# A change to a kernel

A Trainium2 kernel in raw Bass. Each change is traced through the code before it is run; then its result is given, and at the end why.

## The inputs

From the reference program:

~~~python
D_MODEL = 1024
BATCH = 1
SEQ = 2048
DEPTH = 1
D_MIX = D_MODEL
DN_WIDTH = D_MIX // 2
DN_HEADS = 4
DN_HEAD_DIM = DN_WIDTH // DN_HEADS
DN_CONV = 4
DN_CHUNK = 64
CF_WIDTH = D_MIX - DN_WIDTH
CF_KERNEL = 31
IN_COLS = 4 * DN_WIDTH + 2 * DN_HEADS + 2 * CF_WIDTH
N_GROUPS = 8
EXPERTS_PER_GROUP = 8
N_EXPERTS = N_GROUPS * EXPERTS_PER_GROUP
TOP_K = 2
D_EXPERT = D_MODEL // 2
MOE_BLOCK = 128
EPS = 1e-6
N_MOD = 6
kernel_name = "hybrid_deltanet_conformer_hmoe_block"
F32 = jnp.float32
_drawn_inputs = setup_inputs
def setup_inputs(seed: int = 0) -> dict:
    key = jax.random.key(seed)
    ks = jax.random.split(key, 32)
    L, D = DEPTH, D_MODEL
    nrm = lambda k, shape, s: jax.random.normal(k, shape, F32) * s
    gain = lambda k, shape: 1.0 + 0.02 * jax.random.normal(k, shape, F32)
    dt = jnp.exp(jax.random.uniform(ks[7], (L, DN_HEADS), F32) * (math.log(0.1) - math.log(1e-3)) + math.log(1e-3))
    return {
        "x": nrm(ks[0], (BATCH, SEQ, D), 1.0),
        "c": nrm(ks[1], (BATCH, D), 1.0),
        "w_ada": nrm(ks[2], (L, D, N_MOD * D), 0.5 * D ** -0.5),
        "b_ada": nrm(ks[3], (L, N_MOD * D), 0.02),
        "norm_pre_mix": gain(ks[4], (L, D)),
        "norm_post_mix": gain(ks[5], (L, D)),
        "w_in": nrm(ks[6], (L, D, IN_COLS), D ** -0.5),
        "dn_conv_w": nrm(ks[8], (L, DN_CONV, 3 * DN_WIDTH), DN_CONV ** -0.5),
        "dn_a_log": jnp.log(jax.random.uniform(ks[9], (L, DN_HEADS), F32, 1.0, 16.0)),
        "dn_dt_bias": dt + jnp.log(-jnp.expm1(-dt)),
        "dn_norm_w": gain(ks[10], (L, DN_HEAD_DIM)),
        "cf_pw1_b": nrm(ks[11], (L, 2 * CF_WIDTH), 0.02),
        "cf_dw_w": nrm(ks[12], (L, CF_KERNEL, CF_WIDTH), CF_KERNEL ** -0.5),
        "cf_dw_b": nrm(ks[13], (L, CF_WIDTH), 0.02),
        "cf_ln_w": gain(ks[14], (L, CF_WIDTH)),
        "cf_ln_b": nrm(ks[15], (L, CF_WIDTH), 0.02),
        "w_out": nrm(ks[16], (L, D_MIX, D), D_MIX ** -0.5),
        "norm_pre_ffn": gain(ks[17], (L, D)),
        "norm_post_ffn": gain(ks[18], (L, D)),
        "w_router_group": nrm(ks[19], (L, D, N_GROUPS), D ** -0.5),
        "b_router_group": nrm(ks[20], (L, N_GROUPS), 0.01),
        "w_router_expert": nrm(ks[21], (L, D, N_EXPERTS), D ** -0.5),
        "b_router_expert": nrm(ks[22], (L, N_EXPERTS), 0.01),
        "w_gate": nrm(ks[23], (L, N_EXPERTS, D, D_EXPERT), D ** -0.5),
        "w_up": nrm(ks[24], (L, N_EXPERTS, D, D_EXPERT), D ** -0.5),
        "w_down": nrm(ks[25], (L, N_EXPERTS, D_EXPERT, D), D_EXPERT ** -0.5),
    }
def setup_inputs(seed=0):
    import zlib
    import numpy as np
    out = dict(_drawn_inputs(seed))
    spreads = {}
    factors = {'cf_ln_b': 2.693, 'norm_post_ffn': 8.0, 'b_router_expert': 2.887}
    for name, (base, spread) in spreads.items():
        noise = np.random.default_rng([zlib.crc32(name.encode()), seed]).standard_normal(out[name].shape)
        drawn = base * np.exp(spread * noise) if base else spread * noise
        out[name] = __import__('jax').numpy.asarray(drawn.astype(out[name].dtype))
    for name, factor in factors.items():
        out[name] = (out[name] * factor).astype(out[name].dtype)
    return out
~~~

## The kernel

This version passes the check below. Parts that the changes do not touch are left out, as marked.

~~~python
import itertools
from contextlib import ExitStack
import numpy as np
import concourse.bass as bass
from concourse import mybir
from concourse.alu_op_type import AluOpType as ALU
P = 128
SEQ, D = 2048, 1024
NCH = SEQ // P
KD = D // P
HEADS, HD = 4, 128
DNW = HEADS * HD
CFW = D - DNW
# ... lines 14 to 20 left out
NG, EPG = 8, 8
NE = NG * EPG
NR = NG + NE
# ... lines 24 to 26 left out
ROOT_D = float(D) ** 0.5
# ... lines 28 to 40 left out
INV = LEVELS - 1
FREED = INV - 1
# ... lines 43 to 48 stand in the diff
FREE_ROW = 1 << 14
BUSY_TABLE, BUSY_FIRST, BUSY_ROWS, BUSY_LAST = 8, 5, 1, 10
SCRATCH = "Internal"
WIN_COLS, WOUT_COLS, LATE_COLS = KD * IN_COLS, KD * D, 2 * QKVG * P + KD * P
# ... lines 53 to 65 left out
C_ID, C_UI, C_US, C_LS, C_ONE, C_LV = 0, 1, 2, 3, 4, 5
C_MATS = 5 + LEVELS
R_ADA, R_NPM, R_NPF = 0, 6 * D, 7 * D
R_DNN = 8 * D
R_ALOG, R_DT, R_RB = R_DNN + HD, R_DNN + HD + HEADS, R_DNN + HD + 2 * HEADS
R_COLS = R_RB + NR
# ... lines 72 to 76 left out
def rows(side):
# ... lines 78 to 89 left out
def over_cols(ap, n):
    return ap.unsqueeze(2).to_broadcast([ap.shape[0], ap.shape[1], n])
def over_heads(ap, n):
    return ap.unsqueeze(1).to_broadcast([ap.shape[0], n, ap.shape[1]])
def build_mixer(nc, t, r, dram):
    sems = []
    with ExitStack() as own:
        def sb(name, shape, dt=F32):
            return own.enter_context(nc.sbuf_tensor(name, shape, dt))
# ... lines 99 to 101 left out
        xin = t.scratch[:, 0:D]
        junk = sb("junk", [P, D], BF16)
        hT = t.scratch[:, D:2 * D].rearrange("p (k c) -> p k c", k=KD)
        pre = t.scratch[:, 2 * D:].rearrange("p (g c) -> p g c", g=QKVG)
# ... lines 106 to 111 left out
        h2n = sb("h2n", [P, D])
        sq = cv[:, 0:HEADS, :]
        x1 = sb("x1", [P, D])
# ... lines 115 to 145 left out
        lgs = sb("lgs", [P, NR])
        adab = sb("ada_bias", [P, 4 * KD])
        cact, selc = sb("c_act", [P, KD]), sb("tile_rows", [P, 1])
        wa = [t.wout[:, 4 * u:4 * u + 4, :].rearrange("p a (b c) -> p (a b) c", c=512) for u in range(2)]
# ... lines 150 to 155 stand in the diff
        pj = [ps("pj0_ps", [P, 4, P]), ps("pj1_ps", [P, 4, P])]
        misc = ps("misc_ps", [P, 512])
# ... lines 158 to 160 left out
        pjf = [bank[:].rearrange("p a b -> p (a b)") for bank in pj]
        wideT = wide[:].rearrange("p (k c) -> p k c", k=KD)
        ada_part, ada_sum = wide[:, 0:512], wide[:, 512:1024]
        e_cn, e_col, e_rows, e_ids = pjf[1][:, 0:NE], pjf[1][0:NE, NE:NE + 1], pjf[1][:, P:P + 2 * NE], pjf[1][0:1, 2 * P:2 * P + 2]
        m_ssq, m_gate = misc[:, 0:8], misc[:, 8:16]
        m_mean, m_lnr, m_lg, m_var = misc[:, 128:256], misc[:, 256:384], misc[:, 384:384 + NR], misc[:, 40:41]
# ... lines 167 to 170 left out
        (cfa_evac, cfb_evac, q_evac, k_evac, v_evac, z_evac) = map(sem, (
            "cfa_evac", "cfb_evac", "q_evac", "k_evac", "v_evac", "z_evac"))
# ... lines 173 to 204 left out
        ONCE = {name: (signal, n + 1) for signal, names in (
            (vector_once, ("bias_cleared", "selc_set", "masks_placed", "masks_set", "adab_set", "params_set", "scale1_0", "scale1_1",
                           "scale2_0", "scale2_1", "router_set", "early_tot", "picked", "first_ready", "h2T_late")),
            (tensor_once, ("adab_ps", "shift_ps", "early_ps", "picked_ps")), (scalar_once, ("c_silu", "decay_exp")))
            for n, name in enumerate(names)}
        wa_in = [sem(f"w_ada_in{n}") for n in range(ADA_FIRST)]
        win_in = [sem(f"w_in_in{n}") for n in range(6)]
        wout_in = [sem("w_out_in0"), sem("w_out_in1")]
        ada_ps, part_read, sum_ps, sum_read, g2_out = map(sem, (
            "ada_ps", "ada_part_read", "ada_sum_ps", "ada_sum_read", "g2_out"))
# ... lines 215 to 226 left out
        ITEMS = ((COL_CFA, 1, cfa_ps, v_evac, 0), (COL_CFB, 0, cfb_ps, z_evac, 0),
                 (0, 1, q_ps, cfa_evac, 1), (DNW, 0, k_ps, cfb_evac, 1), (2 * DNW, 1, v_ps, q_evac, 1))
        def slot_of(n):
            return n if n < ADA_FIRST else n % 2
        block = own.enter_context(nc.Block())
        @block.sync
        def _(sp):
# ... lines 234 to 242 left out
            def stores(i):
# ... lines 244 to 246 left out
                sp.dma_start(chunk(h2d, i), h2n[:]).then_inc(h2n_out, 16)
# ... lines 248 to 251 left out
            def load_ada(n):
                u = slot_of(n)
                if n >= ADA_FIRST:
                    sp.wait_ge(ada_ps, n - 3 if n < ADA_FIRST + 2 else n - 1)
                sp.dma_start(wa[u], dram["w_ada"].rearrange("(k p) n -> p k n", p=P)[
                    :, :, n * 512:(n + 1) * 512]).then_inc(wa_in[u], 16)
# ... lines 258 to 260 left out
            for n in range(ADA_FIRST):
                load_ada(n)
            for n, (first, last) in enumerate(WIN_PARTS):
                if n == 4:
                    load_x(1)
                    sp.wait_ge(ada_ps, 3)
# ... lines 267 to 279 stand in the diff
                stores(i)
            sp.wait_ge(lg_out, 16 * EARLY)
# ... lines 282 to 287 stand in the diff
            stores(NCH - 2)
            load_xr(NCH - 1)
            sp.wait_ge(o_ss, NCH)
# ... lines 291 to 310 stand in the diff
                for k in range(KD):
                    col = k % (P // PT) * PT
                    mm = pe.matmul(ada_part[col:col + PT, :], cact[:, k:k + 1].to_broadcast([P, PT]), wa[u][:, k, :],
                                   start=(k < P // PT), stop=(k >= P // PT and not (biased and col == 0)))
                if biased:
                    pe.wait_ge(bias_in, 16)
                    mm = pe.matmul(ada_part[0:PT, :], ident[:, n:n + 1].to_broadcast([P, PT]), bias, start=False, stop=True)
                mm.then_inc(ada_ps, 1)
            def ada_total(n):
                pe.wait_ge(part_read, n + 1)
                pe.wait_ge(sum_read, n)
                pe.wait_ge(*ONCE["selc_set"])
                pe.wait_ge(*ONCE["adab_set"])
                m, u = n // 2, n % 2
                if m < 2:
                    for k in range(4):
                        mm = pe.matmul(ada_sum[:, k:k + 1], pb[u][:, k * P:(k + 1) * P], selc[:], start=True, stop=True)
                elif m in (3, 4):
                    for k in range(KD):
                        mm = pe.matmul(ada_sum[rows(u), k:k + 1], pb[u].rearrange("p (q k) -> p k q", k=KD)[:, k, :],
                                       selc[:], start=True, stop=True)
                else:
                    mm = pe.matmul(ada_sum, selc[:].to_broadcast([P, P]), pb[u], start=True, stop=True)
                mm.then_inc(sum_ps, 1)
            def front_transposes(j):
                pe.wait_ge(xn_ready, j + 1)
                pe.wait_ge(v_evac, j)
                pe.wait_ge(z_evac, j)
# ... lines 339 to 341 left out
            def project(j, first, last):
                for g in range(first, last):
                    col, bank, written, reader, same = ITEMS[g // 4]
# ... lines 345 to 350 left out
                    for k in range(KD):
                        mm = pe.matmul(pj[bank][:, g % 4, :], t.win[:, k, col + (g % 4) * P:col + (g % 4 + 1) * P],
# ... lines 353 to 355 left out
            def project_z(j, part):
# ... lines 357 to 359 left out
                for k in range(KD):
                    mm = pe.matmul(pjf[part][:, 0:ZH], hT[:, k, :], t.win[:, k, COL_Z + part * ZH:COL_Z + (part + 1) * ZH],
# ... lines 362 to 364 left out
            def decays(j):
# ... lines 366 to 369 left out
                pe.matmul(m_gate[:, 4:8], t.cst[:, C_ONE, :], g4, start=True, stop=True).then_inc(gates_ps, 1)
# ... lines 371 to 393 left out
            def ln_mean(i):
                pe.wait_ge(csum_ready, i + 1)
                pe.wait_ge(ssn_ready, i + 1)
                pe.matmul(m_mean, t.cst[:, C_ONE, :], csum, start=True, stop=True).then_inc(mean_ps, 1)
            def ln_var(i):
                pe.wait_ge(vsum_ready, i + 1)
                pe.matmul(m_var, lnsq[:, 0, :], t.cst[:, C_ONE, 0:1], start=True, stop=True).then_inc(var_ps, 1)
            def ln_spread(i):
                pe.wait_ge(lnd_ready, i + 1)
                pe.matmul(m_lnr, t.cst[:, C_ONE, :], lnd, start=True, stop=True).then_inc(lnr_ps, 1)
# ... lines 404 to 463 left out
            def last_elimination(i):
# ... lines 465 to 468 left out
                for h, half in in_turns(l, l + 1):
                    bank, slot = placed(l, l + 1)[h, half]
                    pe.matmul(b56[rows(half), bank, slot * BK:(slot + 1) * BK], N_of(l, h, half), V_of(l, h, half),
                              start=True, stop=True)
                for h, half in in_turns(l, l + 1):
# ... lines 474 to 476 left out
                    mm = pe.matmul(b56[rows(half), bank, (2 + slot) * BK:(3 + slot) * BK], V_of(l, h, half),
                                   N_of(l, h, half), start=True, stop=True)
                mm.then_inc(el_ps, 1)
            def last_p(i):
                pe.wait_ge(dn_ready, (i + 1) * INV)
                pe.sem_inc(inverse_step, 1)
                for h in range(HEADS):
                    mm = pe.matmul(b56[rows(1), 0, h * BK:(h + 1) * BK], KX[rows(0), h, :],
                                   DN[rows(0), h // 2, (h % 2) * BK:(h % 2 + 1) * BK], start=True, stop=True)
                mm.then_inc(p6_ps, 1)
            def last_n(i):
                pe.wait_ge(p6_ready, i + 1)
                pe.sem_inc(inverse_step, 1)
                for h in range(HEADS):
                    mm = pe.matmul(b56[rows(0), 1, h * BK:(h + 1) * BK], P6[rows(1), h, :], M[rows(1), h, BK:P],
# ... lines 492 to 523 left out
                    pe.matmul(wide[:, half * 512:(half + 1) * 512], mixT[:, k, :],
                              t.wout[:, k, half * 512:(half + 1) * 512], start=(k == HEADS), stop=False)
            def project_out(i, first, last):
# ... lines 527 to 538 stand in the diff
                                       t.wout[:, k, half * 512:(half + 1) * 512], start=(k == HEADS), stop=(k == HEADS - 1))
                if not first:
                    mm.then_inc(mix_ps, 1)
# ... lines 542 to 547 left out
            def router(i, lns, rows_T=mixT):
                pe.wait_ge(h2T_ready, i + 1)
                pe.wait_ge(cfn_ready, lns)
                for k in range(KD):
                    if isinstance(i, int) and i == NCH - 1 and k == KD // 2:
                        pe.wait_ge(*ONCE["h2T_late"])
                    mm = pe.matmul(m_lg, rows_T[:, k, :], t.wr[:, k, :], start=(k == 0), stop=(k == KD - 1))
                mm.then_inc(lg_ps, 1)
            def router_transposes_aside(i):
                pe.wait_ge(x1_ready, i + 1)
                pe.wait_ge(z_evac, NCH)
                hv = x1[:].rearrange("p (q k) -> p k q", k=KD)
                for k in range(KD):
                    mm = pe.transpose(pj[k // 4][:, k % 4, :], hv[:, k, :], ident)
                mm.then_inc(h2T_ps, 1)
            def shift_logits():
                pe.wait_ge(sum_read, ADA)
                for k in range(KD):
                    mm = pe.matmul(ada_sum[:, 0:NR], t.B2[:, k:k + 1].to_broadcast([P, P]), t.wr[:, k, :], start=(k == 0), stop=(k == KD - 1))
                mm.then_inc(tensor_once, 1)
# ... lines 568 to 574 stand in the diff
                j = i + 1
                if not (isinstance(i, int) and i == 0):
                    keys(i)
                ada_turn(i, 7)
                if front:
                    project(j, 0, 4)
                ada_turn(i, 8)
                if front:
                    project(j, 4, 6)
                scores(i)
                if front:
# ... lines 586 to 591 left out
                ada_turn(i, 9)
                queries_on_state(i)
                if front:
                    project(j, 8, 10)
                done = 10
                for l, groups in enumerate(BESIDE):
                    if l < INV - 1:
# ... lines 599 to 606 stand in the diff
                        ln_spread(i)
                    if front:
# ... lines 609 to 615 left out
                if front:
                    project(j, 18, 19)
                last_n(i)
                if front:
                    project(j, 19, 20)
                new_values(i)
                if front:
                    project_z(j, 0)
                state_and_output(i)
                if front:
# ... lines 626 to 631 left out
                if front:
                    decays(j)
            def filled(n, wide_cols=False):
                for _ in range(n):
                    if wide_cols:
# ... lines 637 to 642 stand in the diff
                pe.matmul(e_cn, t.cst[:, C_ONE, :], t.c.tot, start=True, stop=True)
                pe.matmul(e_col, t.c.tot, t.cst[:, C_ONE, 0:1], start=True, stop=True).then_inc(tensor_once, 1)
            def first_rows():
                pe.wait_ge(*ONCE["picked"])
                for n in range(2):
                    pe.matmul(e_rows[:, n * NE:(n + 1) * NE], first_at[0:NE, n:n + 1].to_broadcast([NE, P]),
                              t.cst[0:NE, C_ID, 0:NE], start=True, stop=True)
                pe.wait_ge(early_in, 80)
                pe.matmul(e_ids, t.iop[0:NE, :], first_at[0:NE, :], start=True, stop=True).then_inc(tensor_once, 1)
# ... lines 652 to 672 stand in the diff
                ln_spread(i)
                last_elimination(i)
# ... lines 675 to 687 left out
                filled(4)
# ... lines 689 to 692 left out
            pe.matmul(ada_sum[:, 0:2 * KD], barow, ident[0:2 * KD, 0:2 * KD], start=True, stop=True).then_inc(tensor_once, 1)
# ... lines 694 to 722 left out
        def _(act):
# ... lines 724 to 748 left out
            def front_qkv(j, n, written, evac):
# ... lines 750 to 753 left out
                act.copy(pre[:, 4 * n:4 * n + 4, DNT - 1:], bank[:]).then_inc(evac, 1)
            def front_z(j):
# ... lines 756 to 761 left out
                act.copy(bar, pjf[1][:, DNW - ZH:ZH]).then_inc(z_evac, 1)
# ... lines 763 to 783 left out
            def key_squares(i):
                act.wait_ge(kr_ps, i + 1)
                act.wait_ge(dS_ps, i)
                act.copy(krow[:], b5[:]).then_inc(k_copied, 1)
# ... lines 788 to 805 left out
            def first_evac(i):
                act.wait_ge(d0_ps, i + 1)
                act.copy(DN0[:, :, 0:BK], b5[:, 0:2, :].rearrange("p a (b c) -> p (a b) c", b=2)).then_inc(d0_ready, 1)
            def level_evac(i, l):
                act.wait_ge(el_ps, i * INV + l + 1)
                if l < INV - 1:
                    act.wait_ge(v_ready, i * FREED + l + 1)
                    ins = act.copy(DN[:], b56[:, :, 0:4 * BK])
                else:
                    act.wait_ge(vn_ps, i)
                    act.copy(DN[rows(0), :, 0:2 * BK], b56[rows(0), :, 2 * BK:4 * BK])
                    act.copy(M[rows(0), :, 0:BK].rearrange("p (b s) c -> p b s c", b=2),
                             b56[rows(0), :, 0:2 * BK].rearrange("p b (s c) -> p b s c", s=2))
                    for bank in range(2):
                        ins = act.copy(M[rows(1), 2 * (1 - bank):2 * (2 - bank), BK:P],
                                       b56[rows(1), bank, 0:2 * BK].rearrange("p (s c) -> p s c", s=2))
                ins.then_inc(dn_ready, 1)
            def last_p_evac(i):
                act.wait_ge(p6_ps, i + 1)
                act.wait_ge(n6_ps, i)
                act.activation(P6[rows(1), :, :], b5[rows(1), 0:2, :].rearrange("p a (b c) -> p (a b) c", b=2),
                               ACT.Copy, scale=-1.0).then_inc(p6_ready, 1)
            def last_n_evac(i):
                act.wait_ge(n6_ps, i + 1)
                act.copy(M[rows(0), :, BK:P], b6[rows(0), 0:2, :].rearrange("p a (b c) -> p (a b) c", b=2)).then_inc(m_ready, 1)
            def values_evac(i):
                act.wait_ge(vn_ps, i + 1)
                act.copy(xv[:], b7[:]).then_inc(vn_ready, 1)
            def heads(i):
                act.wait_ge(oT_ps, i + 1)
                act.copy(mixT[:, 0:HEADS, :], b7[:]).then_inc(oT_ready, 1)
# ... lines 837 to 853 left out
            def h2_aside(i, first, last):
                act.wait_ge(h2T_ps, i + 1)
                act.wait_ge(glu_done, NCH)
                act.wait_ge(z_ready, NCH)
                for k in range(first, last):
# ... lines 859 to 872 stand in the diff
                level_evac(i, 5)
                last_p_evac(i)
# ... lines 875 to 884 left out
            def ada_evac(n):
                act.wait_ge(ada_ps, n + 1)
                if n > 1:
                    act.wait_ge(sum_ps, n - 1)
                act.copy(pb[n % 2], ada_part).then_inc(part_read, 1)
            def ada_turn(i, n):
                if isinstance(i, int) and i == 0:
                    ada_evac(n)
            def turn(i, before, front, ahead):
                j = i + 1
                key_squares(i)
                ada_turn(i, 6)
                ada_turn(i, 7)
                ada_turn(i, 8)
# ... lines 899 to 901 left out
                if front:
# ... lines 903 to 905 left out
                ln_square(i)
                ada_turn(i, 9)
# ... lines 908 to 916 stand in the diff
                level_evac(i, 3)
                ln_act(i, 0, 2)
                level_evac(i, 4)
                ln_act(i, 2, CFG)
                if front:
# ... lines 922 to 927 left out
                if front:
                    front_qkv(j, 2, v_ps, v_evac)
                values_evac(i)
                if front:
                    front_z(j)
                if front:
                    front_gates(j)
                heads(i)
                if front:
# ... lines 937 to 939 left out
                if front:
                    front_decays(j)
            def row(a, n):
                return dram["rows"][:, a:a + n].to_broadcast([P, n])
            act.dma_start(barow, dram["rows"][0, R_ADA:R_ADA + 2 * D].rearrange("(k p) -> k p", p=P)).then_inc(rows_in, 16)
            for n in range(2):
                act.dma_start(adab[:, (2 + n) * KD:(3 + n) * KD], dram["rows"][0, R_ADA + (3 + n) * D:R_ADA + (4 + n) * D].rearrange(
# ... lines 947 to 949 left out
            act.dma_start(t.rbias[:], row(R_RB, NR)).then_inc(rows_in, 16)
            act.wait_ge(*ONCE["bias_cleared"])
            act.dma_start(bias[0:ADA, :], dram["rows"][0, R_ADA:R_ADA + 6 * D].rearrange("(n c) -> n c", n=ADA)).then_inc(bias_in, 16)
            act.wait_ge(params_in, 32)
            act.activation(cact[:], t.chp[:, CH_C:CH_C + KD], ACT.Silu).then_inc(scalar_once, 1)
# ... lines 955 to 960 left out
            act.wait_ge(sum_read, 3)
            front_hT(0, 0, KD // 2)
            ada_evac(3)
            act.wait_ge(sum_read, ADA_FIRST)
            front_hT(0, KD // 2, KD)
            act.dma_start(t.G1[:], row(R_NPM, D)).then_inc(late_in, 16)
            act.dma_start(t.wr[:], dram["w_r"]).then_inc(late_in, 16)
            act.wait_ge(*ONCE["params_set"])
            front_glu_a(0)
            front_glu_b(0)
# ... lines 971 to 976 stand in the diff
            ada_evac(4)
            front_gates(0)
            front_hT(1)
# ... lines 980 to 987 stand in the diff
            last_turn(NCH - 1)
        @block.gpsimd
        def _(pool):
# ... lines 991 to 998 left out
            def front_z(j):
                pool.wait_ge(z_evac, j + 1)
# ... lines 1001 to 1055 left out
            def ln_rstd(i):
# ... lines 1057 to 1060 left out
                pool.tensor_tensor(lnd, ident, lnr[:].to_broadcast([P, P]), ALU.mult).then_inc(lnd_ready, 1)
# ... lines 1062 to 1081 left out
            pool.wait_ge(*ONCE["masks_set"])
# ... lines 1083 to 1116 left out
            pool.wait_ge(*ONCE["params_set"])
# ... lines 1118 to 1127 left out
        def _(dve):
# ... lines 1129 to 1145 left out
            def cf_rounds(j, first, last):
                for r in range(first, last):
                    if r == 0:
                        dve.wait_ge(glu_done, j + 1)
                        dve.wait_ge(mean_ps, j)
                        dve.wait_ge(xc_ready, j)
                    else:
                        dve.wait_ge(cf_tap, j * CFT + r)
                    for g in range(CFG):
                        w = t.chp[:, CH_CFW + g * CFT + r:CH_CFW + g * CFT + r + 1]
                        src = cfpre[:, g, r:r + P]
                        if r == 0:
                            ins = dve.tensor_scalar(cvf[:, g, :], src, w, t.chp[:, CH_DWB + g:CH_DWB + g + 1],
                                                    ALU.mult, ALU.add)
                        else:
                            ins = dve.scalar_tensor_tensor(cvf[:, g, :], src, w, cvf[:, g, :], ALU.mult, ALU.add)
                    ins.then_inc(cf_tap, 1)
# ... lines 1163 to 1180 left out
            def front_ba(j):
                dve.wait_ge(z_evac, j + 1)
# ... lines 1183 to 1245 left out
            def level_v(i, l):
                dve.wait_ge(el_ps, i * INV + l)
                dve.tensor_tensor(V[:].rearrange("p (b s) c -> p b s c", b=2),
                                  b56[:, :, 4 * BK:6 * BK].rearrange("p b (s c) -> p b s c", s=2),
                                  t.cst[:, C_LV + l, 0:BK].unsqueeze(1).unsqueeze(1).to_broadcast([P, 2, 2, BK]),
# ... lines 1251 to 1270 left out
            def post_scaled(i):
                dve.wait_ge(mix_ss, i + 1)
                dve.wait_ge(h2n_out, 16 * i)
                dve.tensor_tensor(h2n[:], wide[:], t.G1[:], ALU.mult).then_inc(mix_normed, 1)
            def post_added(i):
# ... lines 1276 to 1278 left out
                dve.scalar_tensor_tensor(x1[:], h2n[:], rs1, x1[:], ALU.mult, ALU.add).then_inc(x1_ready, 1)
# ... lines 1280 to 1282 left out
            def h2(i, rstd=rs2):
                dve.wait_ge(x1_rstd, i + 1)
                dve.wait_ge(x1_ready, i + 1)
                dve.tensor_scalar(h2n[:], x1[:], rstd, ROOT_D, ALU.mult, ALU.mult).then_inc(h2n_ready, 1)
            def router_parts():
                dve.wait_ge(*ONCE["shift_ps"])
                dve.wait_ge(sum_read, ADA)
                dve.tensor_scalar(t.A2d[:], t.A2[:], ROOT_D, None, ALU.mult)
                dve.tensor_tensor(t.rbias[:], t.rbias[:], ada_sum[:, 0:NR], ALU.add).then_inc(vector_once, 1)
            def logits(i):
                dve.wait_ge(lg_ps, i + 1)
                dve.wait_ge(lg_out, 16 * i)
# ... lines 1295 to 1306 left out
            def ada_read(n):
                dve.wait_ge(sum_ps, n + 1)
                m, u = n // 2, n % 2
                half, r = slice(4 * u, 4 * u + 4), rows(u)
                if m == 0:
                    ins = dve.tensor_tensor(t.B1[:, half], ada_sum[:, 0:4], adab[:, half], ALU.add)
                elif m == 1:
                    dve.tensor_tensor(t.A1[:, half], ada_sum[:, 0:4], adab[:, KD + 4 * u:KD + 4 * u + 4], ALU.add).then_inc(vector_once, 1)
                    dve.wait_ge(*ONCE[f"scale1_{u}"])
                    ins = dve.scalar_tensor_tensor(t.A1[:, half], t.A1[:, half], 1.0,
                                                   t.chp[:, CH_NPRE + 4 * u:CH_NPRE + 4 * u + 4], ALU.add, ALU.mult)
                elif m == 2:
                    dve.wait_ge(late_in, 32)
                    part = t.G1[:, 512 * u:512 * u + 512]
# ... lines 1321 to 1334 stand in the diff
                    ada_read(n)
            def turn(i, before, front, ahead):
                j = i + 1
                keys(i)
                ada_turn(i, 6)
                if front:
# ... lines 1341 to 1344 left out
                cf_rounds(i, FIRST_LATE if isinstance(i, int) and i == 0 else LATE, CFT)
                ada_turn(i, 7)
                if front:
# ... lines 1348 to 1352 left out
                if front:
                    front_glu(j)
                state_values(i)
                ada_turn(i, 8)
                state_output(i)
                if front:
# ... lines 1359 to 1376 stand in the diff
                    dn_conv(j, 0, q_evac)
                    dn_conv(j, 1, k_evac)
                if not ahead:
                    cf_rounds(j, 16, 19)
                new_state(i)
                output(i)
                if front:
                    dn_conv(j, 2, v_evac)
                gate(i)
                if front:
                    front_ba(j)
                    cf_rounds(j, 16 if ahead else 19, 21 if ahead else 24)
                    front_g(j)
                    cf_rounds(j, 21 if ahead else 24, LATE if ahead else LAST_LATE)
            def pick_first():
                dve.wait_ge(*ONCE["early_ps"])
# ... lines 1393 to 1398 left out
            def place_first():
                dve.wait_ge(*ONCE["picked_ps"])
                dve.wait_ge(*ONCE["picked"])
# ... lines 1402 to 1411 left out
            def last_turn(i):
                keys(i)
                scaled_values(i)
                cf_rounds(i, LAST_LATE, CFT)
# ... lines 1416 to 1445 left out
            ROUNDS = (1, 5, 8, 12, 14, 16)
            dve.memset(bias, 0.0).then_inc(vector_once, 1)
            dve.wait_ge(params_in, 32)
            dve.tensor_reduce(selc[:], ident[:, 0:P:PT], AXX, ALU.add).then_inc(vector_once, 1)
            for l in range(INV):
                dve.tensor_copy(t.cst[rows(1), C_LV + l, 0:BK], t.cst[rows(1), C_LV + l, BK:P])
            dve.tensor_copy(strict[rows(0), :], t.cst[rows(0), C_US, 0:BK])
            dve.tensor_copy(strict[rows(1), :], t.cst[rows(1), C_US, BK:P])
            dve.tensor_copy(t.cst[rows(0), C_LV + LEVELS - 1, 0:BK], t.cst[rows(0), C_ID, 0:BK])
            dve.tensor_copy(t.cst[rows(1), C_LV + LEVELS - 1, 0:BK], t.cst[rows(1), C_ID, BK:P]).then_inc(vector_once, 1)
            dve.wait_ge(*ONCE["masks_placed"])
# ... lines 1457 to 1461 left out
            dve.wait_ge(*ONCE["adab_ps"])
            dve.tensor_copy(adab[:, 0:2 * KD], ada_sum[:, 0:2 * KD]).then_inc(vector_once, 1)
            dve.wait_ge(*ONCE["adab_set"])
# ... lines 1465 to 1469 left out
            dve.wait_ge(*ONCE["decay_exp"])
            dve.tensor_scalar(t.nega[:], t.gaterow[:, 0:HEADS], -1.0, None, ALU.mult).then_inc(vector_once, 1)
            for n in range(1, ADA_FIRST):
                ada_read(n)
            dve.wait_ge(*ONCE["params_set"])
# ... lines 1475 to 1478 left out
            cf_rounds(0, 0, 5)
            dn_conv(0, 0, q_evac)
            cf_rounds(0, 5, 7)
            dn_conv(0, 1, k_evac)
            front_xn(1)
            cf_rounds(0, 7, 8)
            dn_conv(0, 2, v_evac)
            cf_rounds(0, 8, 10)
            front_ba(0)
            cf_rounds(0, 10, 13)
            front_g(0)
            ada_read(4)
            cf_rounds(0, 13, 16)
            ada_read(5)
# ... lines 1493 to 1499 stand in the diff
            last_turn(NCH - 1)
    nc.clear_and_free_semaphores(sems)
# ... lines 1502 to 1516 left out
def routing_programs(r, t, dram):
# ... lines 1518 to 1585 left out
    def route_gpsimd(pool):
# ... lines 1587 to 1612 left out
        pool.tensor_copy(rankers[:, 1, :], t.cst[:, C_ONE, :]).then_inc(rankers_set, 1)
# ... lines 1614 to 1639 left out
    def route_tensor(pe):
# ... lines 1641 to 1644 left out
        pe.matmul(ccol, tot, t.cst[:, C_ONE, 0:1], start=True, stop=True).then_inc(rank_ps, 1)
# ... lines 1646 to 1659 left out
        pe.matmul(basr, t.cst[0:NE, C_ONE, :], diag[0:NE, :], start=True, stop=True).then_inc(base_ps, 1)
# ... lines 1661 to 1795 left out
def build_experts_and_combine(nc, r, t, dram):
    with ExitStack() as own:
        def sb(name, shape, dt=F32):
            return own.enter_context(nc.sbuf_tensor(name, shape, dt))
# ... lines 1800 to 1853 left out
        def _(sp):
# ... lines 1855 to 1891 left out
            sp.dma_start(G2[:], dram["g2"].to_broadcast([P, D])).then_inc(g2_in, 16)
            sp.dma_start(npf, dram["rows"][:, R_NPF:R_NPF + D].to_broadcast([P, D])).then_inc(g2_in, 16)
# ... lines 1894 to 1905 left out
        def _(pool):
# ... lines 1907 to 1933 left out
            pool.memset(hp2[:, 1:2], D * EPS).then_inc(hp_set, 1)
# ... lines 1935 to 2024 left out
        def _(act):
# ... lines 2026 to 2041 left out
            def hid_evac(s):
                act.wait_ge(hidT_done, s + 1)
                act.wait_ge(y1_done, s)
                for k in range(0, KE, 2):
                    act.copy(hT[:, k:k + 2, :], hp[:, k:k + 2, :]).then_inc(hidT_ready, 1)
# ... lines 2047 to 2158 left out
def choose_group(dve, then, c, at, shifted=None):
    n = at.stop - at.start
    G = c.lg[:, at, 0:NG]
    E = c.lg[:, at, NG:NR].rearrange("p t (g e) -> p t g e", g=NG)
    then(dve.tensor_reduce(c.gm[:, at], G, AXX, ALU.max))
    ins = dve.tensor_tensor(c.ge[:, at], G, over_cols(c.gm[:, at], NG), ALU.subtract)
# ... lines 2165 to 2167 left out
    then(dve.tensor_tensor(c.W[:, at].rearrange("p t e g -> p t g e"), E,
                           c.ohg[:, at].unsqueeze(3).to_broadcast([P, n, NG, EPG]), ALU.mult))
    then(dve.tensor_reduce(c.sel[:, at], c.W[:, at], AXX, ALU.add))
def choose_experts(dve, then, c, at, gap_ready=None):
# ... lines 2172 to 2177 left out
    ins = dve.tensor_tensor(c.ew[:, at], c.m2[:, at], c.m1[:, at], ALU.subtract)
# ... lines 2179 to 2181 left out
    then(dve.tensor_tensor(c.W[:, at], c.ohg[:, at].unsqueeze(3).to_broadcast([P, n, NG, EPG]),
                           c.sel2[:, at].unsqueeze(2).to_broadcast([P, n, NG, EPG]), ALU.mult))
def build(nc, dram):
    with ExitStack() as ctx:
        def sb(where, name, shape, dt=F32):
            return where.enter_context(nc.sbuf_tensor(name, shape, dt))
        t, r = Tiles(), Tiles()
        t.ctx, t.nc = ctx, nc
        t.cst = sb(ctx, "cst", [P, C_MATS, P])
        t.A2, t.B2 = sb(ctx, "A2", [P, KD]), sb(ctx, "B2", [P, KD])
        t.scratch = sb(ctx, "scratch", [P, 2 * D + QKVG * (DNT - 1 + P)])
        t.c = choice_tiles(t.scratch)
        t.home = sb(ctx, "home", [P, WIN_COLS + WOUT_COLS + LATE_COLS])
# ... lines 2195 to 2199 left out
        slots = t.home[:, SLOT:3 * SLOT].rearrange("p (v c) -> p v c", v=2)
        r.longgu = [t.home[:, 0:2 * KD * DE].rearrange("p (k f) -> p k f", f=DE)]
        r.longdn = [t.home[:, 2 * KD * DE:SLOT].rearrange("p (k f) -> p k f", f=D)]
        r.shortgu = slots[:, :, 0:2 * KD * DE].rearrange("p v (k f) -> p v k f", f=DE)
        r.shortdn = slots[:, :, 2 * KD * DE:].rearrange("p v (k f) -> p v k f", f=D)
        with ExitStack() as mix:
            t.A1, t.B1 = sb(mix, "A1", [P, KD]), sb(mix, "B1", [P, KD])
            t.chp = sb(mix, "chp", [P, CH_COLS])
            t.G1 = sb(mix, "G1", [P, D])
            t.dnn = sb(mix, "dnn", [P, HD])
# ... lines 2210 to 2217 stand in the diff
            build_mixer(nc, t, r, dram)
        r.ids, r.tok, r.wts = t.c.ids.bitcast(U32), t.c.tok.bitcast(U32), t.c.wts
# ... lines 2220 to 2223 left out
        with ExitStack() as wts:
            r.xg, r.gcol = sb(wts, "xg", [P, D]), sb(wts, "gather_rows", [P, 1], U32)
            r.slot1, r.G2 = sb(wts, "long1", [P, SLOT]), sb(wts, "G2", [P, D])
            r.longgu.append(r.slot1[:, 0:2 * KD * DE].rearrange("p (k f) -> p k f", f=DE))
            r.longdn.append(r.slot1[:, 2 * KD * DE:SLOT].rearrange("p (k f) -> p k f", f=D))
# ... lines 2229 to 2233 left out
    cst = np.stack(mats, axis=1).astype(np.float32)
# ... lines 2235 to 2243 left out
def kernel(**inputs):
# ... lines 2245 to 2255 left out
    rows = np.concatenate([a[n][0].reshape(-1) for n in (
        "b_ada", "norm_post_mix", "norm_post_ffn", "dn_norm_w", "dn_a_log", "dn_dt_bias",
        "b_router_group", "b_router_expert")])[None, :]
    w_r = np.concatenate([a["w_router_group"][0], a["w_router_expert"][0]], axis=1).reshape(P, KD, NR)
    feeds = {"x": a["x"][0], "chp": chp, "rows": rows, "w_ada": a["w_ada"][0], "w_in": cols(a["w_in"][0]),
# ... lines 2261 to 2264 left out
    arrays, dram = {}, {}
# ... lines 2266 to 2268 left out
        dram[n] = nc.dram_tensor(f"in_{n}_dram", v.shape, mybir.dt.from_np(v.dtype), kind="ExternalInput").ap()
    for n, shape, dt in (("x1", (SEQ, D), F32), ("h2", (SEQ, D), F32), ("y", (2 * SEQ, D), F32),
                         ("lg", (NCH, P, NR), F32), ("g2", (1, D), F32), ("table", (P * (STEPS + 2), 1), U32)):
        dram[n] = nc.dram_tensor(f"{n}_dram", shape, dt, kind=SCRATCH).ap()
# ... lines 2273 to 2276 left out
~~~

## The check

Each version is built for the chip and then run in the instruction-level simulator with its race detector on. The run must end, and the outputs must be finite and agree with the reference within bounds. A version can fail by a data race, a semaphore race, a deadlock, NaN or inf, wrong values, a read of memory that it has not written, or a refusal by the build. The simulator fills memory that was never written with NaN and refuses most reads of bytes that still belong to an earlier tile. The race detector takes semaphore waits and drains, with what follows from them, as order. Queue order serves between TensorE's matmuls and transposes, except in the row-tile case below; on another engine it does not order a compute instruction's write after an earlier compute instruction's read, whatever the distance. It also counts as data races, when nothing orders them, two engines on one PSUM bank and 32-partition quadrant, reads included; two matmuls from different row tiles of one tiling mode into one bank and quadrant; and two Pool instructions in which different Q7 cores both read or both write the same 16 partitions, the cores being counted from each operand's start partition. A wait on an engine's compute instruction covers its earlier compute instructions. Most reads of SBUF or PSUM bytes last written under another tensor's name are refused, padding included.

## Change 1, to the kernel above

~~~diff
--- before.py
+++ after.py
@@ -43,6 +43,7 @@
 EARLY = NCH - 2
 ADA = 6 * D // 512
 ADA_FIRST = 4
+ADA_EARLY = ADA - 2
 PT = 32
 RANK_BITS, STEP_BITS, WIDTH_BITS = 11, 7, 2
 AT_STEP, AT_WIDTH, AT_ROW = 1 << RANK_BITS, 1 << (RANK_BITS + STEP_BITS), 1 << (RANK_BITS + STEP_BITS + WIDTH_BITS)
@@ -150,6 +151,8 @@
         wa += [t.win[:, :, 2 * DNW:3 * DNW], t.win[:, :, COL_Z:COL_Z + DNW]]
         pb = [h2n[:, 512 * u:512 * u + 512] for u in range(2)]
         bias, barow = x1[:, 0:512], x1[0:2 * KD, 512:512 + P]
+        wg = [t.home[:, KD * 512 * u:KD * 512 * (u + 1)].rearrange("p (k c) -> p k c", k=KD) for u in range(2)]
+        pg, bg, g2row = (t.home[:, 2 * KD * 512 + D * n:2 * KD * 512 + D * (n + 1)] for n in range(3))
         def ps(name, shape):
             return own.enter_context(nc.psum_tensor(name, shape, F32))
         wide = ps("wide_ps", [P, D])
@@ -267,13 +270,11 @@
                 if n == 5:
                     sp.wait_ge(ada_ps, 4)
                 sp.dma_start(t.win[:, :, first:last], dram["w_in"][:, :, first:last]).then_inc(win_in[n], 16)
-            for n in range(ADA_FIRST, ADA):
+            for n in range(ADA_FIRST, ADA_EARLY):
                 load_ada(n)
             for u in range(2):
-                sp.wait_ge(ada_ps, ADA - 1 + u)
+                sp.wait_ge(ada_ps, ADA_EARLY - 1 + u)
                 sp.dma_start(t.wout[:, 4 * u:4 * u + 4, :], dram["w_out"][:, 4 * u:4 * u + 4, :]).then_inc(wout_in[u], 16)
-            sp.wait_ge(sum_read, ADA)
-            sp.dma_start(dram["g2"], h2n[0:1, :]).then_inc(g2_out, 16)
             with sp.Fori(0, NCH - 2) as i:
                 load_x(i + 2)
                 load_xr(i)
@@ -282,6 +283,11 @@
             sp.wait_ge(xnT_ps, NCH)
             sp.wait_ge(z_ps, NCH)
             sp.dma_start(t.c.lg[:, 0:EARLY, :], dram["lg"][0:EARLY].rearrange("t p e -> p t e")).then_inc(early_in, 16)
+            for u in range(2):
+                n = ADA_EARLY + u
+                sp.dma_start(wg[u], dram["w_ada"].rearrange("(k p) n -> p k n", p=P)[
+                    :, :, n * 512:(n + 1) * 512]).then_inc(wa_in[2], 16)
+            sp.dma_start(bg[0:1, :], dram["rows"][:, R_ADA + ADA_EARLY * 512:R_ADA + ADA * 512]).then_inc(wa_in[2], 16)
             sp.wait_ge(dn_tap, 12 * NCH)
             sp.dma_start(t.c.io8, dram["io8"]).then_inc(early_in, 16)
             load_xr(NCH - 2)
@@ -291,20 +297,22 @@
             sp.dma_start(t.rkc, dram["rkc"]).then_inc(early_in, 16)
             sp.dma_start(t.iop, dram["iop"]).then_inc(early_in, 16)
             sp.dma_start(t.ids0, dram["ids"]).then_inc(early_in, 16)
+            sp.wait_ge(sum_read, ADA)
+            sp.dma_start(dram["g2"], g2row[0:1, :]).then_inc(g2_out, 16)
             stores(NCH - 1)
+            sp.wait_ge(g2_out, 16)
             sp.wait_ge(*ONCE["first_ready"])
             long = sp.value_load(r.first[0:1, 0:1], min_val=0, max_val=NE - 1)
             short = sp.value_load(r.first[0:1, 1:2], min_val=0, max_val=NE - 1)
             for m in range(3):
                 load_long(sp, r, dram, m, long, 0)
                 load_short(sp, r, dram, m, short, 0)
-            sp.wait_ge(g2_out, 16)
             sp.wait_ge(x1_out, 16 * NCH)
             sp.wait_ge(h2n_out, 16 * NCH)
         @block.tensor
         def _(pe):
             def ada(n):
-                u, biased = slot_of(n), n // 2 in (2, 5)
+                u, biased = slot_of(n), n // 2 == 2
                 pe.wait_ge(wa_in[u], 16 if n < ADA_FIRST else 16 * (n // 2))
                 pe.wait_ge(*ONCE["c_silu"])
                 pe.wait_ge(part_read, n)
@@ -527,12 +535,12 @@
                 if first:
                     pe.wait_ge(cf_ready, i + 1)
                     pe.wait_ge(h2T_ready, i)
+                    pe.wait_ge(*ONCE["router_set"])
                 else:
                     pe.wait_ge(oT_ready, i + 1)
                 if isinstance(i, int) and i == 0:
                     pe.wait_ge(wout_in[1 if first else 0], 16)
-                    pe.wait_ge(sum_read, ADA)
-                    pe.wait_ge(*ONCE["router_set"])
+                    pe.wait_ge(sum_read, ADA_EARLY)
                 for half in range(2):
                     for k in range(first, last):
                         mm = pe.matmul(wide[:, half * 512:(half + 1) * 512], mixT[:, k, :],
@@ -568,7 +576,7 @@
             def ada_turn(i, n):
                 if isinstance(i, int) and i == 0:
                     ada_total(n - 1)
-                    if n < ADA:
+                    if n < ADA_EARLY:
                         ada(n)
             BESIDE = (2, 2, 1, 1, 1, 1)
             def turn(i, before, front, ahead):
@@ -599,8 +607,8 @@
                         eliminate(i, l)
                     else:
                         last_elimination(i)
-                    if l < 3:
-                        ada_turn(i, 10 + l)
+                    if l == 0:
+                        ada_turn(i, 10)
                     if l == 1:
                         ln_var(i)
                     if l == 2:
@@ -637,6 +645,19 @@
                         pe.matmul(pjf[0], ident, t.cst[:, C_UI:C_UI + 4, :], start=True, stop=True)
                     else:
                         pe.matmul(pj[0][:, 0, :], ident, t.cst[:, C_UI, :], start=True, stop=True)
+            def gate2_parts(u):
+                pe.wait_ge(wa_in[2], 16 + 3 * 16)
+                pe.wait_ge(z_evac, NCH)
+                for k in range(KD):
+                    col = k % (P // PT) * PT
+                    mm = pe.matmul(pjf[u][col:col + PT, :], cact[:, k:k + 1].to_broadcast([P, PT]), wg[u][:, k, :],
+                                   start=(k < P // PT), stop=(k >= P // PT))
+                mm.then_inc(ada_ps, 1)
+            def gate2_total(u):
+                pe.wait_ge(part_read, ADA_EARLY + u + 1)
+                pe.matmul(pjf[u][0:1, :], selc[:], pg[:, 512 * u:512 * (u + 1)], start=True, stop=False)
+                pe.matmul(pjf[u][0:1, :], t.cst[0:1, C_ONE, 0:1], bg[0:1, 512 * u:512 * (u + 1)], start=False,
+                          stop=True).then_inc(sum_ps, 1)
             def early_counts():
                 pe.wait_ge(*ONCE["early_tot"])
                 pe.wait_ge(h2T_ready, NCH - 1)
@@ -652,21 +673,20 @@
             def last_turn(i):
                 keys(i)
                 scores(i)
+                gate2_parts(0)
                 queries_on_state(i)
-                pe.wait_ge(z_evac, NCH)
-                filled(10)
+                gate2_parts(1)
                 keys_on_state(i)
                 first_transposes(i)
-                filled(3)
                 eliminate(i, 0)
                 ln_mean(i)
-                filled(3)
+                gate2_total(0)
                 eliminate(i, 1)
-                filled(3)
+                gate2_total(1)
                 eliminate(i, 2)
-                filled(3)
                 eliminate(i, 3)
                 ln_var(i)
+                pe.wait_ge(sum_read, ADA)
                 filled(3)
                 eliminate(i, 4)
                 filled(2)
@@ -859,14 +879,24 @@
                     ins = act.activation(glut_zn[:, k, :], pj[k // 4][:, k % 4, :], ACT.Identity, scale=t.A2d[:, k:k + 1])
                 if last == KD:
                     ins.then_inc(h2T_ready, 1)
+            def gate2_evac(u):
+                act.wait_ge(ada_ps, ADA_EARLY + u + 1)
+                act.copy(pg[:, 512 * u:512 * (u + 1)], pjf[u]).then_inc(part_read, 1)
+            def gate2_kept(u):
+                act.wait_ge(sum_ps, ADA_EARLY + u + 1)
+                act.copy(g2row[0:1, 512 * u:512 * (u + 1)], pjf[u][0:1, :]).then_inc(sum_read, 1)
             def last_turn(i):
                 key_squares(i)
                 mix_squares(i - 1)
+                gate2_evac(0)
+                gate2_evac(1)
                 first_evac(i)
                 level_evac(i, 0)
                 level_evac(i, 1)
                 ln_square(i)
+                gate2_kept(0)
                 level_evac(i, 2)
+                gate2_kept(1)
                 x1_squares(i - 1)
                 level_evac(i, 3)
                 level_evac(i, 4)
@@ -908,9 +938,7 @@
                 level_evac(i, 0)
                 if before:
                     h2(i - 1)
-                ada_turn(i, 10)
                 level_evac(i, 1)
-                ada_turn(i, 11)
                 if front:
                     front_qkv(j, 0, q_ps, q_evac)
                 level_evac(i, 2)
@@ -971,6 +999,7 @@
             front_qkv(0, 0, q_ps, q_evac)
             front_qkv(0, 1, k_ps, k_evac)
             front_ss(1)
+            act.wait_ge(*ONCE["router_set"])
             front_qkv(0, 2, v_ps, v_evac)
             qkv(0)
             front_z(0)
@@ -980,8 +1009,7 @@
             ada_evac(5)
             front_decays(0)
             turn(0, False, True, True)
-            act.wait_ge(sum_read, ADA)
-            act.wait_ge(*ONCE["router_set"])
+            act.wait_ge(sum_read, ADA_EARLY)
             with act.Fori(1, NCH - 2) as i:
                 turn(i, True, True, True)
             turn(NCH - 2, True, True, False)
@@ -1321,14 +1349,12 @@
                     ins = dve.scalar_tensor_tensor(part, part, ROOT_D, ada_sum, ALU.mult, ALU.mult)
                 elif m == 3:
                     ins = dve.tensor_tensor(t.B2[r, :], ada_sum[r, 0:KD], adab[r, 2 * KD:3 * KD], ALU.add)
-                elif m == 4:
+                else:
                     dve.tensor_tensor(t.A2[r, :], ada_sum[r, 0:KD], adab[r, 3 * KD:4 * KD],
                                       ALU.add).then_inc(vector_once, 1)
                     dve.wait_ge(*ONCE[f"scale2_{u}"])
                     ins = dve.scalar_tensor_tensor(t.A2[r, :], t.A2[r, :], 1.0, t.chp[r, CH_NFFN:CH_NFFN + KD],
                                                    ALU.add, ALU.mult)
-                else:
-                    ins = dve.tensor_copy(pb[u][0:1, :], ada_sum[0:1, :])
                 ins.then_inc(sum_read, 1)
             def ada_turn(i, n):
                 if isinstance(i, int) and i == 0:
@@ -1359,18 +1385,18 @@
                     cf_rounds(j, 0, 1)
                 for l in range(1, INV):
                     level_v(i, l)
-                    if l < 4:
-                        ada_turn(i, 8 + l)
+                    if l == 1:
+                        ada_turn(i, 9)
                     if l == 2:
                         ln_eps(i)
                     if l == 3:
                         ln_scale(i)
                     if l == 4 and before:
                         logits(i - 1)
+                    if front:
+                        cf_rounds(j, ROUNDS[l - 1], ROUNDS[l])
                     if l == 5 and isinstance(i, int) and i == 0:
                         router_parts()
-                    if front:
-                        cf_rounds(j, ROUNDS[l - 1], ROUNDS[l])
                 if ahead:
                     front_xn(i + 2)
                 if front:
@@ -1493,7 +1519,6 @@
             cf_rounds(0, 16, FIRST_LATE)
             turn(0, False, True, True)
             dve.wait_ge(*ONCE["router_set"])
-            dve.wait_ge(g2_out, 16)
             with dve.Fori(1, NCH - 2) as i:
                 turn(i, True, True, True)
             turn(NCH - 2, True, True, False)
@@ -2210,8 +2235,8 @@
             t.gaterow, t.babias = sb(mix, "gaterow", [P, 2 * HEADS]), sb(mix, "babias", [P, 2 * HEADS])
             t.nega, t.halfb = sb(mix, "nega", [P, HEADS]), sb(mix, "halfb", [P, 2 * CFG])
             t.rbias = sb(mix, "rbias", [P, NR])
+            t.wr = sb(mix, "wr", [P, KD, NR])
             t.A2d = sb(mix, "A2_root_d", [P, KD])
-            t.wr = sb(mix, "wr", [P, KD, NR])
             t.win = t.home[:, 0:WIN_COLS].rearrange("p (k c) -> p k c", k=KD)
             t.wout = t.home[:, WIN_COLS:WIN_COLS + WOUT_COLS].rearrange("p (k c) -> p k c", k=KD)
             t.late = t.home[:, WIN_COLS + WOUT_COLS:].rearrange("p (g c) -> p g c", c=P)
~~~

### Trace

1. The diff, in order.
- Constants: `ADA_EARLY = ADA - 2`. ADA = 6*1024//512 = 12, so ADA_EARLY = 10.
- Views: `wg`, `pg`, `bg`, `g2row` over `t.home`, columns 0..8192 and 8192..11264.
- SP: loads n = 4..9 only; wout waits at `ada_ps` 9 and 10; the g2 store moves late; two gate loads and a bias row on `wa_in[2]`.
- PE: `biased` only for m = 2; `project_out` waits `router_set` in its `if first` branch, no longer only in chunk 0, and `sum_read` 10 in chunk 0; `ada_turn` stops at 10; `gate2_parts`, `gate2_total`; `last_turn` rearranged.
- ACT: `gate2_evac`, `gate2_kept`; turns 10 and 11 dropped; a new `act.wait_ge(*ONCE["router_set"])` before `front_qkv(0, 2, v_ps, v_evac)`; `sum_read` wait 10 before the loop.
- DVE: m = 5 branch gone; turns 10 and 11 gone; `router_parts` after `cf_rounds`; the g2_out wait gone.
- Allocation: `t.wr` and `t.A2d` swapped.

2. Early ada pipeline. PE `ada_turn(0, n)` totals n-1 and starts n while n < 10, so `ada(9)` is the last and `ada_turn(i, 10)` totals 9. ACT evacuates 6..9 in turn 0, and DVE reads 6, 7, 8 and then 9 at l = 1. `ada_total(9)` needs `part_read` 10 from `ada_evac(9)` and `sum_read` 9 from `ada_read(8)`; both come earlier on their queues. The slots: n = 8 waits `wa_in[0]` for 64, which is four loads into slot 0. The wout loads at `ada_ps` 9 and 10 follow the last reads of slots 0 and 1. The pipeline itself closes, with `sum_read` standing at 10 after turn 0.

3. The late semaphore `wa_in[2]`. It holds 16 from n = 2. Three DMAs add 48, and `pe.wait_ge(wa_in[2], 16 + 3 * 16)` asks 64, the full total. The Trainium skill's DMA page warns that two DMAs in flight on one semaphore make an intermediate count meaningless; the full sum still means that all landed. Closed.

4. Late bytes in `t.home`. WIN_COLS = 8*3080 = 24640, so all new views (up to 11264) lie inside `t.win`. SP issues the loads after `z_ps` NCH, when chunk 15's projections are over. The name is `t.home` throughout. `bg` row 0 is written by DMA and `pg` by `gate2_evac` before `gate2_total` reads them; `g2row` row 0 is written by `gate2_kept` before the store. The first expert load into these columns follows `sp.wait_ge(g2_out, 16)`, which follows `sum_read` 12. Whether `t.rkc`, `t.iop` or `t.ids0` lie there is in lines left out.

5. Late PSUM. `gate2_parts(u)` writes bank `pjf[u]` after `z_evac` NCH. `gate2_total(u)` waits `part_read` 11+u, so ACT's read of that bank is done. ACT reads `pjf[0]` while PE writes `pjf[1]`, which is a different bank. `filled` comes only after `pe.wait_ge(sum_read, ADA)`, hence after both `gate2_kept` reads. The operands are SBUF into PSUM, 512 columns each, legal for a matmul. Closed for the printed lines.

6. Late queue order. PE's `gate2_total(0)` needs `gate2_evac(0)`, which ACT issues before `first_evac`. `gate2_kept(0)` follows `ln_square`, and PE issues `ln_mean` before `gate2_total(0)`. No cycle shows in `last_turn` taken alone.

7. Which waits still ask for 12? `sum_read` stays at 10 until `gate2_kept` in ACT's `last_turn`. The lines `pe.wait_ge(sum_read, ADA)` in `shift_logits` and `dve.wait_ge(sum_read, ADA)` in `router_parts` stand outside every hunk: `shift_logits` ends at line 567, the next hunk begins at 568, and `router_parts` lies between hunks. ADA remains 12.
DVE calls `router_parts()` in turn 0 at l = 5. It needs `sum_read` 12, which needs `gate2_kept(1)`, which needs PE's `last_turn`. PE cannot get there: `project_out` for chunk 0 waits `router_set`, the increment that ends `router_parts`. DVE and PE wait on each other. This is a cycle on every schedule.

8. Does the new ACT wait stop the run even sooner? `router_set` is the eleventh name of `vector_once`: bias_cleared 1, selc_set 2, masks_placed 3, masks_set 4, adab_set 5, params_set 6, scale1_0 7, scale1_1 8, scale2_0 9, scale2_1 10, router_set 11. Increments 9 and 10 come from `ada_read(8)` and `ada_read(9)` in DVE's turn 0, and 11 from `router_parts`.
ACT now waits for 11 in its prologue, ahead of `front_qkv(0, 2, v_ps, v_evac)`, `front_z(0)` and `ada_evac(4)`. DVE's prologue reaches `dn_conv(0, 2, v_evac)`, whose body is left out, and then certainly `ada_read(4)` with `dve.wait_ge(sum_ps, 5)`. The fifth `sum_ps` comes from `ada_total(4)`, whose first wait is `part_read` 5, the increment of ACT's `ada_evac(4)`. That stands behind the new wait.
So ACT waits for DVE's eleventh increment, DVE waits for PE's total 4, and PE waits for ACT's evacuation 4.

9. Could anything else supply `vector_once` 11? Later increments (early_tot, picked) belong to DVE's last turn, which stands behind the same queue. `ada_read` emits the scale2 increments only in `else`, m = 4, n = 8 and 9. No other printed source exists, so the cycle of step 8 stays closed.

10. Could another fault show before it? Up to the blocked point the prologue is almost unchanged: loads 4 and 5 as before, `biased` still covers n = 4 and 5, and no gate2 instruction has run. Swapping `t.wr` and `t.A2d` only moves addresses. Nothing printed gives a race or a stale read before the stop.

11. Weighing. The late gate2 code holds up in the printed lines. Two cycles are certain: ACT's prologue wait on `router_set` ahead of `ada_evac(4)`, met first, and the unchanged `sum_read` 12 waits in `router_parts` and `shift_logits`, met in turn 0. The forecast is a deadlock with ACT, DVE and PE stuck before chunk 0's turn ends.

Verdict before the run: it deadlocks (chance of passing: 3 in 100).

### Result

The version deadlocked.

~~~text
DeadlockException: Deadlock detected!
simulate(): machine quiescent with 49 timeline(s) still parked — deadlock:
  core 0 I-2335: parked on SemWait { wait: SyncWait { sync_type: semaphore, id: 231, ant_name: Some("vector_once"), wait_mode: sem_ge_imm, wait_value: Some(11), wait_reg: None }, receive_overhead_ns: 4 }
  core 0 I-2884: parked on SemWait { wait: SyncWait { sync_type: semaphore, id: 137, ant_name: Some("g_ready"), wait_mode: sem_ge_imm, wait_value: Some(1), wait_reg: None }, receive_overhead_ns: 8 }
  core 0 I-3302: parked on SemWait { wait: SyncWait { sync_type: semaphore, id: 123, ant_name: Some("v_evac"), wait_mode: sem_ge_imm, wait_value: Some(1), wait_reg: None }, receive_overhead_ns: 7 }
[cut]
~~~

## Trying a fix

Steps 8 and 7. The first parked line, I-2335 on `vector_once` at 11, is step 8's `router_set` wait; the `v_evac` line at 1 sits behind it. The message is cut. The wait belongs after `turn(0, ...)`; both unchanged `sum_read` waits must ask `ADA_EARLY`.

~~~diff
--- before.py
+++ after.py
@@ -570,5 +570,5 @@
                 mm.then_inc(h2T_ps, 1)
             def shift_logits():
-                pe.wait_ge(sum_read, ADA)
+                pe.wait_ge(sum_read, ADA_EARLY)
                 for k in range(KD):
                     mm = pe.matmul(ada_sum[:, 0:NR], t.B2[:, k:k + 1].to_broadcast([P, P]), t.wr[:, k, :], start=(k == 0), stop=(k == KD - 1))
@@ -1000,5 +1000,4 @@
             front_qkv(0, 1, k_ps, k_evac)
             front_ss(1)
-            act.wait_ge(*ONCE["router_set"])
             front_qkv(0, 2, v_ps, v_evac)
             qkv(0)
@@ -1011,4 +1010,5 @@
             turn(0, False, True, True)
             act.wait_ge(sum_read, ADA_EARLY)
+            act.wait_ge(*ONCE["router_set"])
             with act.Fori(1, NCH - 2) as i:
                 turn(i, True, True, True)
@@ -1315,5 +1315,5 @@
             def router_parts():
                 dve.wait_ge(*ONCE["shift_ps"])
-                dve.wait_ge(sum_read, ADA)
+                dve.wait_ge(sum_read, ADA_EARLY)
                 dve.tensor_scalar(t.A2d[:], t.A2[:], ROOT_D, None, ALU.mult)
                 dve.tensor_tensor(t.rbias[:], t.rbias[:], ada_sum[:, 0:NR], ALU.add).then_inc(vector_once, 1)
~~~

ACT reaches `ada_evac(4)` again, and `sum_read` 10 is supplied by `ada_read(9)` at l = 1, so `shift_logits` and `router_parts` can run in turn 0. ACT's wait stands before the loop whose turns read `t.A2d`. The late gate code then runs for the first time. Its columns in `t.home` beside views in left-out lines, and the one-row bias matmul after the 128-row one, are the main risks. Chance of passing: 77 in 100.

The patched version passed the check.

The run confirms that the four edits together end the deadlock; no hunk was tested alone, and the patched version was not run on a chip. The patch cures the fault and keeps the late gate. "the `v_evac` line at 1 sits behind it": its increment does; the parked wait is likely DVE's, in left-out lines. "whose turns read `t.A2d`" guesses too: the printed read is in `h2_aside`. Neither `sum_read` wait could stay at 12, but the one in `router_parts` could also be dropped: its `shift_ps` wait already implies `sum_read` 10 once `shift_logits` asks for it.

## Why change 1 failed

An engine's queue is in order, so a wait may not stand ahead of anything that the signalling engine needs before its increment. Before change 1 ACT waited for `router_set` only after `turn(0, False, True, True)`.

The second cycle has the rule that a wait may ask only for increments that can come before it. Before change 1, ada turns 10 and 11 in turn 0 supplied the last two of `sum_read`.

A chip would hang too: the Trainium skill's page on hangs names unsatisfiable semaphore waits as a cause. Not run on a chip.

The trace in hindsight. Step 8 decided it, and the message bears it out.

Its link "DVE waits for PE's total 4" is a true dependency, but likely not where DVE stopped: DVE likely parks earlier, in `dn_conv(0, 2, v_evac)`, whose `v_evac` increment is also behind ACT's wait. The step named that call but set it aside because its body is left out.

Step 7's cycle was not reached in the failing run, so no run shows it alone; the patched version lowers exactly those two waits. Steps 3 to 6 on the late gate were not reached there either; the patched version keeps that code and passed, which also answers step 4's open question about left-out views as far as the check goes. Step 9 leans partly on left-out lines.

To carry over. When a change moves a wait on a one-time signal earlier in an engine's queue, or postpones increments of a counter, list what the signalling engine must receive first and check that none of it is issued behind the wait, and recheck every remaining wait on that counter, those outside the hunks included.
